# FFN entry rework: two whole gate/up column tiles instead of four, normalisation and block sums moved into the first seven-product pair with its own product order

A Trainium2 kernel in Tile, reviewed for correctness before it was run.

## The reference

~~~python
import jax, jax.numpy as jnp
from jax import lax
import numpy as np
D_MODEL = 1024
BATCH = 1
SEQ = 512
DEPTH = 2
CHUNK = 64
N_A_LAYERS = DEPTH // 2
N_B_LAYERS = DEPTH - N_A_LAYERS
MLA_HEADS = 8
Q_LORA = 384
KV_LORA = 256
NOPE_DIM = 128
ROPE_DIM = 64
V_DIM = 128
ROPE_THETA = 10000.0
Q_BLOCK = 128
B_HEADS = 16
B_HEAD_DIM = 64
LEFT_CHUNKS = 8
BAND = (LEFT_CHUNKS + 1) * CHUNK
MAX_REL = 256
REL_TABLE = MAX_REL + CHUNK
D_FF = -(-8 * D_MODEL // (3 * 256)) * 256
EPS = 1e-6
kernel_name = "yoco_mla_chunked_relbias_swiglu_sandwich"
def rms_norm(x, g):
    xf = x.astype(jnp.float32)
    y = xf * lax.rsqrt(jnp.mean(xf * xf, axis=-1, keepdims=True) + EPS)
    return (y * g.astype(jnp.float32)).astype(x.dtype)
def rope_tables(positions, dtype):
    inv = 1.0 / (ROPE_THETA ** (jnp.arange(0, ROPE_DIM, 2, dtype=jnp.float32) / ROPE_DIM))
    ang = positions.astype(jnp.float32)[..., None] * inv
    return jnp.cos(ang).astype(dtype), jnp.sin(ang).astype(dtype)
def apply_rope(t, cos, sin):
    t1, t2 = jnp.split(t, 2, axis=-1)
    return jnp.concatenate([t1 * cos - t2 * sin, t2 * cos + t1 * sin], axis=-1)
def swiglu(h, w_gate, w_up, w_down):
    return (jax.nn.silu(h @ w_gate) * (h @ w_up)) @ w_down
def mla_mixer(h, cos, sin, w_a, g_q, w_uq, g_kv, w_ukv, w_o):
    B, S, _ = h.shape
    a = h @ w_a
    cq, ckv, kr = jnp.split(a, [Q_LORA, Q_LORA + KV_LORA], axis=-1)
    q = (rms_norm(cq, g_q) @ w_uq).reshape(B, S, MLA_HEADS, NOPE_DIM + ROPE_DIM)
    q_nope = q[..., :NOPE_DIM]
    q_rope = apply_rope(q[..., NOPE_DIM:], cos[:, :, None], sin[:, :, None])
    kv = (rms_norm(ckv, g_kv) @ w_ukv).reshape(B, S, MLA_HEADS, NOPE_DIM + V_DIM)
    k_nope, v = kv[..., :NOPE_DIM], kv[..., NOPE_DIM:]
    k_rope = apply_rope(kr, cos, sin)
    scale = (NOPE_DIM + ROPE_DIM) ** -0.5
    n_blk = S // Q_BLOCK
    key_chunk = jnp.arange(S) // CHUNK
    def to_blocks(t):
        return jnp.moveaxis(t.reshape(B, n_blk, Q_BLOCK, *t.shape[2:]), 1, 0)
    def block_attn(args):
        qn, qr, blk = args
        s = (jnp.einsum('bqhd,bkhd->bhqk', qn, k_nope, preferred_element_type=jnp.float32)
             + jnp.einsum('bqhr,bkr->bhqk', qr, k_rope, preferred_element_type=jnp.float32)) * scale
        q_chunk = (blk * Q_BLOCK + jnp.arange(Q_BLOCK)) // CHUNK
        mask = key_chunk[None, :] <= q_chunk[:, None]
        s = jnp.where(mask[None, None], s, -jnp.inf)
        p = jax.nn.softmax(s, axis=-1).astype(v.dtype)
        return jnp.einsum('bhqk,bkhd->bqhd', p, v)
    o = lax.map(block_attn, (to_blocks(q_nope), to_blocks(q_rope), jnp.arange(n_blk)))
    o = jnp.moveaxis(o, 0, 1).reshape(B, S, MLA_HEADS * V_DIM)
    return o @ w_o
def gather_band(t):
    B, S = t.shape[:2]
    n_c = S // CHUNK
    tp = jnp.pad(t, ((0, 0), (LEFT_CHUNKS * CHUNK, 0), (0, 0), (0, 0)))
    tp = tp.reshape(B, n_c + LEFT_CHUNKS, CHUNK, *t.shape[2:])
    band = jnp.stack([tp[:, j:j + n_c] for j in range(LEFT_CHUNKS + 1)], axis=2)
    return band.reshape(B, n_c, BAND, *t.shape[2:])
def shared_kv(x, g_src, w_kv):
    B, S, _ = x.shape
    kv = (rms_norm(x, g_src) @ w_kv).reshape(B, S, 2, B_HEADS, B_HEAD_DIM)
    return gather_band(kv[:, :, 0]), gather_band(kv[:, :, 1])
def chunked_mixer(h, k_band, v_band, w_q, rel_table, w_o):
    B, S, _ = h.shape
    n_c = S // CHUNK
    q = (h @ w_q).reshape(B, n_c, CHUNK, B_HEADS, B_HEAD_DIM)
    dist = LEFT_CHUNKS * CHUNK + jnp.arange(CHUNK)[:, None] - jnp.arange(BAND)[None, :]
    idx = jnp.clip(dist, -(CHUNK - 1), MAX_REL) + (CHUNK - 1)
    bias = rel_table.astype(jnp.float32)[:, idx]
    valid = (jnp.arange(n_c)[:, None] - LEFT_CHUNKS + jnp.arange(BAND)[None, :] // CHUNK) >= 0
    s = jnp.einsum('bnqhd,bnkhd->bnhqk', q, k_band, preferred_element_type=jnp.float32)
    s = s * (B_HEAD_DIM ** -0.5) + bias[None, None]
    s = jnp.where(valid[None, :, None, None, :], s, -jnp.inf)
    p = jax.nn.softmax(s, axis=-1).astype(v_band.dtype)
    o = jnp.einsum('bnhqk,bnkhd->bnqhd', p, v_band).reshape(B, S, B_HEADS * B_HEAD_DIM)
    return o @ w_o
def setup_inputs(seed: int = 0) -> dict:
    key = jax.random.key(seed)
    ks = iter(jax.random.split(key, 32))
    f32 = jnp.float32
    def w(shape, fan_in):
        return jax.random.normal(next(ks), shape, f32) * (fan_in ** -0.5)
    def gain(shape):
        return 1.0 + 0.05 * jax.random.normal(next(ks), shape, f32)
    x = jax.random.normal(next(ks), (BATCH, SEQ, D_MODEL), f32)
    offsets = jax.random.randint(next(ks), (BATCH, 1), 0, 4096, dtype=jnp.int32)
    positions = (jnp.arange(SEQ, dtype=jnp.int32)[None, :] + offsets).astype(jnp.int32)
    return {
        "x": x,
        "positions": positions,
        "attn_pre_g": gain((DEPTH, D_MODEL)),
        "attn_post_g": gain((DEPTH, D_MODEL)),
        "ffn_pre_g": gain((DEPTH, D_MODEL)),
        "ffn_post_g": gain((DEPTH, D_MODEL)),
        "ffn_w_gate": w((DEPTH, D_MODEL, D_FF), D_MODEL),
        "ffn_w_up": w((DEPTH, D_MODEL, D_FF), D_MODEL),
        "ffn_w_down": w((DEPTH, D_FF, D_MODEL), D_FF),
        "mla_w_a": w((N_A_LAYERS, D_MODEL, Q_LORA + KV_LORA + ROPE_DIM), D_MODEL),
        "mla_g_q": gain((N_A_LAYERS, Q_LORA)),
        "mla_w_uq": w((N_A_LAYERS, Q_LORA, MLA_HEADS * (NOPE_DIM + ROPE_DIM)), Q_LORA),
        "mla_g_kv": gain((N_A_LAYERS, KV_LORA)),
        "mla_w_ukv": w((N_A_LAYERS, KV_LORA, MLA_HEADS * (NOPE_DIM + V_DIM)), KV_LORA),
        "mla_w_o": w((N_A_LAYERS, MLA_HEADS * V_DIM, D_MODEL), MLA_HEADS * V_DIM),
        "kv_src_g": gain((D_MODEL,)),
        "w_kv_shared": w((D_MODEL, 2 * B_HEADS * B_HEAD_DIM), D_MODEL),
        "b_w_q": w((N_B_LAYERS, D_MODEL, B_HEADS * B_HEAD_DIM), D_MODEL),
        "b_rel_table": 0.2 * jax.random.normal(next(ks), (N_B_LAYERS, B_HEADS, REL_TABLE), f32),
        "b_w_o": w((N_B_LAYERS, B_HEADS * B_HEAD_DIM, D_MODEL), B_HEADS * B_HEAD_DIM),
    }
def reference(x, positions, attn_pre_g, attn_post_g, ffn_pre_g, ffn_post_g,
              ffn_w_gate, ffn_w_up, ffn_w_down,
              mla_w_a, mla_g_q, mla_w_uq, mla_g_kv, mla_w_ukv, mla_w_o,
              kv_src_g, w_kv_shared, b_w_q, b_rel_table, b_w_o):
    cos, sin = rope_tables(positions, x.dtype)
    k_band = v_band = None
    for layer in range(DEPTH):
        h = rms_norm(x, attn_pre_g[layer])
        if layer < N_A_LAYERS:
            a = layer
            y = mla_mixer(h, cos, sin, mla_w_a[a], mla_g_q[a], mla_w_uq[a],
                          mla_g_kv[a], mla_w_ukv[a], mla_w_o[a])
        else:
            b = layer - N_A_LAYERS
            y = chunked_mixer(h, k_band, v_band, b_w_q[b], b_rel_table[b], b_w_o[b])
        x = x + rms_norm(y, attn_post_g[layer])
        h = rms_norm(x, ffn_pre_g[layer])
        f = swiglu(h, ffn_w_gate[layer], ffn_w_up[layer], ffn_w_down[layer])
        x = x + rms_norm(f, ffn_post_g[layer])
        if layer == N_A_LAYERS - 1:
            k_band, v_band = shared_kv(x, kv_src_g, w_kv_shared)
    return x
_drawn_inputs = setup_inputs
def setup_inputs(seed=0):
    import zlib
    import numpy as np
    out = dict(_drawn_inputs(seed))
    spreads = {}
    factors = {}
    for name, (base, spread) in spreads.items():
        noise = np.random.default_rng([zlib.crc32(name.encode()), seed]).standard_normal(out[name].shape)
        drawn = base * np.exp(spread * noise) if base else spread * noise
        out[name] = __import__('jax').numpy.asarray(drawn.astype(out[name].dtype))
    for name, factor in factors.items():
        out[name] = (out[name] * factor).astype(out[name].dtype)
    return out
~~~

## The kernel before

This version passed the check below.

Parts that the change does not touch are left out, as marked.

~~~python
import math
from contextlib import ExitStack, contextmanager, nullcontext
import numpy as np
import concourse.bass as bass
import concourse.tile as tile
from concourse import mybir
from concourse.masks import make_identity
from concourse._compat import with_exitstack
F32 = mybir.dt.float32
F32R = mybir.dt.float32r
I32 = mybir.dt.int32
AF = mybir.ActivationFunctionType
OP = mybir.AluOpType
AX = mybir.AxisListType
PSUM = bass.MemoryType.PSUM
D, S, P = 1024, 512, 128
KT = D // P
CHUNK = 64
H_A, NOPE, ROPE, VD = 8, 128, 64, 128
QL, KVL = 384, 256
H_B, HD = 16, 64
MAX_REL = 256
FF = 2816
NF = FF // P
N_WHOLE = 4
EPS = 1e-6
BIG = 1e30
NQT = S // P
INV_FREQ = [float.fromhex(v) for v in """
0x1.0000000000000p+0 0x1.7ff2220000000p-1 0x1.1feb340000000p-1 0x1.afd1360000000p-2
0x1.43d1360000000p-2 0x1.e5a8460000000p-3 0x1.6c310e0000000p-3 0x1.111aee0000000p-3
0x1.99999a0000000p-4 0x1.33281a0000000p-4 0x1.ccab840000000p-5 0x1.59742a0000000p-5
0x1.030dc60000000p-5 0x1.84869e0000000p-6 0x1.235a720000000p-6 0x1.b4f7e40000000p-7
0x1.47ae140000000p-7 0x1.eb73600000000p-8 0x1.7089380000000p-8 0x1.145cee0000000p-8
# ... lines 35 to 39 left out
def _cut(v):
    hi = round(v * 1024.0) / 1024.0
    return hi, float(np.float32(v - hi))
def _reduced(n):
    from fractions import Fraction
# ... lines 45 to 47 left out
P_HI, P_LO = _cut(_PI2)
C20_HI, C20_LO = _cut(_reduced(2**20))
C10_HI, C10_LO = _cut(_reduced(2**10))
MAGIC = 1.5 * 2.0**23
@with_exitstack
def trunk(ctx: ExitStack, tc: tile.TileContext, a, out):
    nc = tc.nc
    V = nc.vector
    consts = ctx.enter_context(tc.tile_pool(name="consts", bufs=1))
    up = ctx.enter_context(tc.tile_pool(name="up", bufs=1))
    wp = ctx.enter_context(tc.tile_pool(name="wp", bufs=1))
    sp = ctx.enter_context(tc.tile_pool(name="sp", bufs=12))
    ps = ctx.enter_context(tc.tile_pool(name="ps", bufs=1, space=PSUM))
    NU = 39
# ... lines 62 to 66 left out
    def U(dt=F32, name="u"):
        return up.tile([P, S], dt, tag="u", name=name_(name), bufs=NU)
    def phase(name):
        return tc.tile_pool(name=name, bufs=1, reuse_waits="tile")
    def bank(tag="mm", name="b"):
        return ps.tile([P, S], F32, tag=tag, name=name_(name), bufs={"mm": 4, "s": 2, "t": 2}[tag])
    def small(name="sm"):
        return sp.tile([P, 4], F32, tag="small", name=name_(name))
    ALL = slice(0, S)
    HALF = (slice(0, S // 2), slice(S // 2, S))
    LO, HI = slice(0, 64), slice(64, 128)
    gains = consts.tile([P, a["gains"].shape[1]], F32, name="gains")
    nc.scalar.dma_start(gains, a["gains"])
    zero = consts.tile([P, 1], F32, name="zero")
# ... lines 81 to 87 left out
    ident = consts.tile([P, P], F32, name="ident")
    make_identity(nc, ident)
    mhalf = consts.tile([P, 4], F32, name="mhalf")
    nc.gpsimd.memset(mhalf, -0.5)
    ones = consts.tile([P, 1], F32, name="ones")
    nc.gpsimd.memset(ones, 1.0)
    hpi = consts.tile([P, 1], F32, name="hpi")
# ... lines 95 to 97 left out
    G_APRE, G_APOST, G_FPRE, G_FPOST = (0, 1), (2, 3), (4, 5), (6, 7)
# ... lines 99 to 106 left out
        tc.cur_priority -= n
        yield
        tc.cur_priority += n
    def split(dst_hi, dst_lo, src):
        return (nc.scalar.copy(dst_hi, src),
                V.tensor_tensor(dst_lo, src, dst_hi.bitcast(F32), op=OP.subtract))
    def split_scaled(dst_hi, dst_lo, src, col):
        return (nc.scalar.activation(dst_hi, src, AF.Copy, scale=col),
                V.scalar_tensor_tensor(dst_lo, src, col, dst_hi.bitcast(F32), op0=OP.mult, op1=OP.subtract))
    class Pair:
        def __init__(self, src):
            self.src, self.raw, self.then, self.made = src, {}, None, False
        def tile(self, n, pool_=wp, tag="raw", bufs=5):
            t = pool_.tile([P, 1024], F32, tag=tag, name=name_("raw"), bufs=bufs)
            nc.sync.dma_start(t, self.src[n])
            return t
        def begin(self):
            r, self.made = self.raw, True
            r[0] = r[3] = r[6] = self.tile(2, wide[0], "sum", 2)
            r[4] = self.tile(2, wide[0], "sum2", 2)
            for j, n in ((0, 3), (4, 0)):
                with tc.issue_after(last_pow[0].ins):
                    nc.gpsimd.dma_start(r[j], self.src[n], accum_op=OP.add)
        def load(self, j):
            if j == 0:
                if not self.made:
                    self.raw[4] = self.tile(2, wide[0], "sum2", 2)
                self.raw[5] = self.tile(3)
            elif j in (1, 2):
                self.raw[j] = self.tile(j - 1)
        def sums(self, j):
            def plus(t, x, y):
                V.tensor_tensor(t, x, y, op=OP.add)
            r = self.raw
            if j == 0 and not self.made:
                r[0] = r[3] = r[6] = wide[0].tile([P, 1024], F32, tag="sum", name=name_("raw"), bufs=2)
                plus(r[0], r[4], r[5])
            elif j in (3, 6):
                plus(r[j], r[j], r[j // 3])
            elif j == 4 and not self.made:
                plus(r[4], r[4], r[1])
            elif j == 1 and self.then:
                self.then.begin()
    wide = [None]
    class Down:
        A11, A22, A12, E1, E2, E3, E6 = range(7)
        TILES = -(-NF // 4)
        PLAN = {**{s: (3, e) for e, s in enumerate((9, 11, 13, 15, 17, 19))},
                **{s: (4, e) for e, s in enumerate((14, 16, 20, 22, 24, 26))}}
        def __init__(self, src):
            self.src, self.at = src, {}
# ... lines 158 to 160 left out
        def load(self, j, i):
            if j in (self.A11, self.A22):
                self.fetch(j, i, 3 if j else 0, (("raw",) * 5 + ("sum",), ("sum", "sum2", "sum2", "u", "u", "u"))[j][i])
            elif j == self.A12:
                self.fetch("a21", i, 2, "h")
                self.fetch(j, i, 1, "u")
        def fetch(self, to, i, q, tag):
            n, src = self.width(i), self.src[q, i]
            if tag in ("u", "h"):
                parts = []
                for c in range(0, n, S):
                    t = U(name="wd") if tag == "u" else wide[0].tile([P, S], F32, tag="h", name=name_("wd"), bufs=2 * NF - 4)
                    nc.sync.dma_start(t, src[:, c:c + S])
                    parts.append(t)
            else:
                t = (wp if tag == "raw" else wide[0]).tile([P, 1024], F32, tag=tag, name=name_("raw"),
                                                           bufs=5 if tag == "raw" else 2)
                nc.sync.dma_start(t[:, :n], src[:, :n])
                parts = [t[:, :n]]
# ... lines 180 to 187 left out
        def sums(self, j, i):
            j, e = self.PLAN.get(self.TILES * j + i, (None, 0))
            if j == self.E1:
                self.plus(j, e, "a21", self.A22)
                t = self.at[self.E3, e] = self.at["a21", e]
                for c, p in enumerate(t):
                    nc.gpsimd.dma_start(p, self.src[0, e, :, c * S:c * S + S], accum_op=OP.add)
            elif j == self.E2:
                self.plus(j, e, self.E1, self.A11)
                t = self.at[self.E6, e] = self.at[self.A12, e]
                for c, p in enumerate(t):
                    nc.gpsimd.dma_start(p, self.at[j, e][0][:, c * S:c * S + S], accum_op=OP.add)
    class Feed:
        def __init__(self):
            self.plan, self.raw, self.ready, self.pos, self.room = [], [], [], 0, {}
            self.behind, self.gate, self.low = {}, None, None
        def add(self, src, n, gain=None, room=None):
            self.plan.append((src, n, gain, room))
        def add_pairs(self, src):
            n = src.shape[0]
            pairs = [Pair(src[p]) for p in range(n)]
            for p, pair in enumerate(pairs):
                pair.then = pairs[p + 1] if p + 1 < n else None
                for j in range(7):
                    self.plan.append((pair, 1024, j, None))
        def add_down(self, src):
            d = Down(src)
            for j in range(7):
                for i in range(d.TILES):
                    self.plan.append((d, d.width(i), (j, i), None))
        def load(self, i):
            while len(self.raw) <= min(i, len(self.plan) - 1):
                src, n, j, _ = self.plan[len(self.raw)]
                if isinstance(src, Down):
                    src.load(*j)
                    self.raw.append(None)
                    continue
                if isinstance(src, Pair):
                    src.load(j)
                    self.raw.append(None)
                    continue
                t = wp.tile([P, 1024], F32, tag="raw", name=name_("raw"), bufs=5)
                if self.gate is not None:
                    nc.gpsimd.tensor_copy(t[:1, :1], self.gate[:1, :1])
                nc.sync.dma_start(t[:, :n], src[:, :n])
                self.raw.append(t)
        def split(self, i):
            while len(self.ready) <= min(i, len(self.plan) - 1):
                j = len(self.ready)
                self.load(j + 2)
                raw, (src, n, gain, room) = self.raw[j], self.plan[j]
                for f in range(j, min(j + 8, len(self.plan))):
                    if f < j + 5 and isinstance(self.plan[f][0], Pair) or isinstance(self.plan[f][0], Down):
                        self.load(f)
                if isinstance(src, Down):
                    src.sums(*gain)
                    raw = src.at[gain]
# ... lines 245 to 254 left out
                if room is None:
                    at_ = 24 if isinstance(src, Pair) else 0
                    pieces = [tuple(wp.tile([P, 1152], F32R, tag=t, name=name_("w" + t), bufs=3)[:, at_:at_ + 1024]
# ... lines 258 to 281 left out
                self.ready.append(at)
        def next(self, n, ahead=True):
            i = self.pos
            self.pos += 1
            assert self.plan[i][1] == n
            self.split(i + int(ahead))
            return self.ready[i]
        def ahead(self, n=0):
            self.split(self.pos + n)
    feed = Feed()
# ... lines 292 to 294 left out
    def mm3(o, l, r, start, stop):
# ... lines 296 to 298 left out
        return last_mm[0]
    def proj(n_out, n_k, kc, rhs, banks, ahead=True):
        cols = n_out * P
        for c in range(0, n_k, kc):
            m = min(kc, n_k - c)
            w = feed.next(m * cols, ahead)
            for kk in range(m):
# ... lines 306 to 309 left out
                for j in range(n_out):
                    mm3(banks[j], w(kk * cols + j * P, P), rhs[c + kk], c + kk == 0, c + kk == n_k - 1)
                    yield True
    def run(gen):
        for _ in gen:
            pass
    def some(gen, n):
        last = None
        for _ in range(n):
# ... lines 319 to 342 left out
    class Sum:
# ... lines 344 to 346 left out
        def add(self, src, h=None):
# ... lines 348 to 365 left out
            return ins
        def total(self, h=None, ahead=0):
            t = bank("t", "tot")
            q = range(NQT) if h is None else (2 * h, 2 * h + 1)
# ... lines 370 to 375 left out
    last_pow = [None]
    def rstd(v):
        r = small("r")[:, :v.shape[1]]
        last_pow[0] = nc.gpsimd.tensor_tensor(r, v, mhalf[:, :v.shape[1]], op=OP.pow)
# ... lines 380 to 389 left out
    def spread(col, first=0):
# ... lines 391 to 394 left out
        return b
    def spread_sb(col):
        b = spread(col)
        o = U(name="bc")
        nc.scalar.copy(o, b)
        return o
    def sums_ring(n):
        ring = [pool[0].tile([P, 32], F32, tag=f"sums{i}", name=name_("sums"), bufs=1) for i in range(n)]
# ... lines 403 to 405 left out
    def spread_dma(sums, i, m):
        t = pool[0].tile([P, 32], F32, tag="sumt", name=f"sumt_{i}", bufs=2)
# ... lines 408 to 417 left out
    class Head:
# ... lines 419 to 433 left out
        def turn(self, qt):
            if self.pt is None:
                self.pt = [pool[0].tile([P, NQT, S], F32R, tag=t, name=name_(t), bufs=n)
# ... lines 437 to 445 left out
    def attention(n_heads, start, fill, first, units, after, pace=()):
# ... lines 447 to 462 left out
        for i in range(slots + 3):
# ... lines 464 to 477 left out
            if 2 <= i < slots + 2:
                t, qt = divmod(i - 2, NQT)
                heads[t].turn(qt)
            if after:
                scaled(i)
            weave(first + rate * (i + 1))
        scaled(slots + 3)
    class Post:
        def __init__(self, gain, make=U, op=OP.add):
            self.gain, self.make, self.sum, self.y, self.r = gain, make, Sum(make), [], {}
            self.op = op
        def keep(self, b, k, c):
# ... lines 490 to 492 left out
        def add(self, b):
            self.keep(b, len(self.y), ALL)
            self.sum.add(b)
        def half(self, h, k, banks):
            for b in banks:
                ins = self.sum.add(b[:, HALF[h]], h)
            for i, b in enumerate(banks):
                self.keep(b[:, HALF[h]], k + i, HALF[h])
            return ins
        def add_half(self, h, banks, rest, n1, n2, end=None):
            with first(40):
                ins = self.half(h, KT - len(banks), banks)
            with behind(end):
                at = some(rest, n1)
            with behind(end and at):
                v = self.sum.total(h, 200)
            with first(200):
                r = rstd(v)
                fence = V.tensor_copy(small("f")[:, :v.shape[1]], r),
            for n in range(len(feed.ready), len(feed.ready) + 6):
                feed.behind[n] = fence
            at = some(rest, n2)
            with behind(end and at):
                self.r[h] = spread(r, 2 * h)
        def finish(self, b):
            t = [bank("s", "tot") for _ in range(2)]
            sq = self.make(name="sq")
            for src in (self.sum.acc, sq):
                if src is sq:
                    nc.scalar.activation(sq[:, HALF[1]], b[:, HALF[1]], AF.Square, scale=self.sum.scale)
                for i in range(2):
                    nc.tensor.matmul(t[i][:, :1], src[:, (2 + i) * P:(3 + i) * P], ones,
                                     start=src is not sq, stop=src is sq)
            self.keep(b[:, HALF[1]], KT - 1, HALF[1])
            v = small("v")[:, :2]
            for i in range(2):
                V.tensor_copy(v[:, i:i + 1], t[i][:, :1])
            self.r[1] = spread(rstd(v), 2)
        def apply(self, x, h, each, to=None):
            c = HALF[h]
# ... lines 533 to 548 left out
    def out_proj(rhs, n_k, post, have, n_last, late):
# ... lines 550 to 563 left out
        def half(h, i, b):
# ... lines 565 to 567 left out
            for c in chunks[::-1] if h and end else chunks:
                size = min(kc, n_k - c * kc)
                if not h:
                    ws[i, c] = feed.next(size * m * P, not end or c + 1 < len(chunks))
                for kk in range(size):
                    n += 1
# ... lines 574 to 576 left out
                if h and end and c >= len(chunks) - 2:
                    feed.ahead(len(chunks) - 1 - c)
        b = end = None
        for h in range(2):
            k = KT - sum(last)
            for i, m in enumerate(last):
                first_ = late and not h and not i
                before, b = b, [bank("s"), bank()] if first_ else [bank() for _ in range(m)]
                rest = half(h, i, b)
                if first_:
                    some(rest, 6)
                    for t in late:
                        run(t)
                if h and not i:
                    post.add_half(0, before, rest, 9, 11 if late else 8, end if late else None)
                elif i:
                    if not h:
                        some(rest, 2)
                    post.half(h, k - last[i - 1], before)
                end = weave(rest, 2 if first_ else 4)
                k += m
            if not h:
                feed.ahead(3)
        return b
    class Split:
        def __init__(self, x, gain, make=U):
            self.x, self.gain, self.xs, self.sum = x, gain, [], Sum(make)
        def each(self, k, h):
            c = HALF[h]
            if len(self.xs) <= k:
                self.xs.append((U(F32R, "xh"), U(F32R, "xl")))
            t = cut(self.xs[k], c)
            if self.gain is None:
                return split(*t, self.x[k][:, c])
            return split_scaled(*t, self.x[k][:, c], g(self.gain, k))
        def squares(self, h):
            for k in range(KT):
                self.sum.add(self.x[k][:, HALF[h]], h)
    KC = {2: 4, 1: 8}
    GROUPS = {KT: (2, 2, 2, 2)}
# ... lines 617 to 622 left out
            at += m
        if in_turn:
            chunks[1:3] = chunks[2:0:-1]
        for chunk in chunks:
            feed.add(*chunk)
    w_o = [{2 * i: a["w_o"][l, i] for i in range(4)} for l in range(2)]
    def plan_ffn(i):
        for c in range(4):
            feed.add(a["w_gu0"][i, c], 1024, room="h")
        for f in range(N_WHOLE - 2):
            for c in range(2):
                feed.add(a["w_gu"][i, f, c], 1024)
        feed.add_pairs(a["w_pair"][i])
        feed.add_down(a["w_down"][i])
    for k in range(KT):
        feed.add(a["w_akv"][k], 384)
    for k in range(KT // 2):
        feed.add(a["w_aq"][k], 768)
    feed.add(a["w_uv"][0], 1024)
    feed.add(a["w_uqr"][0], 768)
    feed.add(a["w_qk"][0], 640)
# ... lines 644 to 685 left out
    inv = consts.tile([P, 1], F32, name="inv")
# ... lines 687 to 786 left out
    nsq = consts.tile([P, 4], F32, name="nsq")
# ... lines 788 to 790 left out
    def A(name):
        return pool[0].tile([P, S], F32R, tag="a", name=name_(name), bufs=15)
    va = [pool[0].tile([P, 2, D], F32R, tag="v", name=f"va{tt}", bufs=4) for tt in range(NQT)]
    mask = pool[0].tile([P, S], F32, tag="mask", name="mask", bufs=1)
# ... lines 795 to 896 left out
    def start_a(h):
# ... lines 898 to 907 left out
        def pv(pth, ptl):
# ... lines 909 to 921 left out
            rw = spread_dma(sums, h, 1) if far else None
            def rest():
                V.tensor_tensor(of, of, rw if far else spread(s_), op=OP.mult)
                oh, ol = U(F32R, "oh"), U(F32R, "ol")
# ... lines 926 to 935 left out
    def ffn(i, x_src, osp, firsts, late=()):
        hp = tc.tile_pool(name=f"ffn{i}", bufs=1, reuse_waits="tile")
# ... lines 938 to 940 left out
        def H(dt=F32, name="h"):
            return hp.tile([P, S], dt, tag="h", name=name_(name), bufs=2 * NF - 4)
        feed.room["h"] = halves_of(lambda: H(F32R, "wh"))
        x = fetch(x_src)
        post = Post(G_APOST[i], H)
        last = out_proj(osp, KT, post, firsts, 2, late)
        sx = Split(x, G_FPRE[i], H)
        xs = sx.xs
        banks = [bank(), bank(), bank("s"), bank("s")]
        ws = []
        def half(h):
            for c in range(4):
                if not h:
                    ws.append(feed.next(1024))
                for k in (2 * c, 2 * c + 1):
                    for j in range(4):
                        mm3(banks[j][:, HALF[h]], ws[c]((k % 2) * S + j * P, P), cut(xs[k], HALF[h]),
                            k == 0, k == KT - 1)
                        yield
        rest = half(0)
        post.apply(x, 0, sx.each)
        post.add_half(1, last, rest, 9, 14)
        run(rest)
        sx.squares(0)
        post.apply(x, 1, sx.each)
        run(half(1))
        sx.squares(1)
        for k in range(KT):
            nc.sync.dma_start(a["mid"][:, k], x[k])
        tb = []
        more = blocks_of(x, G_FPRE[i], H, tb)
        next(more)
        b = [bank(), bank()]
        rest = proj(2, KT, 4, xs, b)
        some(rest, 3)
        v = sx.sum.total()
        r = rstd(v)
        eps = sp.tile([P, 4], F32, tag="eps", name=f"eps_{i}", bufs=1)
        V.tensor_scalar(eps, v, EPS, None, op0=OP.mult)
        some(rest, 7)
        rb = spread_sb(r)
        next(more)
        banks.extend(b)
        hid = Hidden(H)
        for f in range(N_WHOLE):
            if f < 3:
                b = banks[2 * f:2 * f + 2]
                if f == 2:
                    run(rest)
            else:
                b = [bank(), bank()]
                run(proj(2, KT, 4, xs, b))
            t = U(name="gt")
            V.tensor_tensor(t, b[0], rb, op=OP.mult)
            nc.scalar.activation(t, t, AF.Silu)
            h = hid.room()
            V.scalar_tensor_tensor(h, t, -1.0, b[1], op0=OP.mult, op1=OP.mult)
            hid.add(h)
            if f == 1:
                next(more)
        products(xs, tb, rb, hid, by_tokens(H) if i else None)
        post = (AfterLast if i else After)(i, eps, H)
        down(hid, post)
        st.close()
        return post
    def rows_of(tt):
        return out[tt * P:(tt + 1) * P]
    def by_tokens(make):
        for k in range(KT):
            x = make(name="x")
# ... lines 1011 to 1020 left out
    class Hidden:
# ... lines 1022 to 1025 left out
        STEPS = [(j, i) for j in range(7) for i in range(Down.TILES)]
        def ahead(self, n):
            while len(self.ready) <= min(n, len(self.STEPS) - 1):
                j, i = self.STEPS[len(self.ready)]
# ... lines 1030 to 1035 left out
                self.ready.append((h, l))
        def room(self):
            self.n += 1
            return (U if self.n > NF - 2 else self.make)(name="hd")
        def add(self, h):
# ... lines 1041 to 1062 left out
            for j, t, w in ((Down.E1, 0, 0), (Down.E2, 1, 1), (Down.E3, 2, 2), (Down.A22, 3, 3)):
                if self.n == NF:
                    self.pieces[j].append([m[w]])
                elif o:
                    self.pieces[j].append([self.two[t]])
    def down(hid, post):
        al, ga = [bank(name="al") for _ in range(2)], [bank(name="ga") for _ in range(2)]
        be, de = [bank("s", "be") for _ in range(2)], [bank("t", "de") for _ in range(2)]
# ... lines 1071 to 1117 left out
    class After:
        def __init__(self, layer, eps, make):
            self.layer, self.eps, self.make = layer, eps, make
            self.y = [[None] * NQT for _ in range(2)]
            self.ss = [sp.tile([P, 4], F32, tag=f"ss{o}", name=f"ss{o}_{layer}", bufs=1) for o in range(2)]
            self.v = sp.tile([P, 4], F32, tag="ssv", name=f"ssv_{layer}", bufs=1)
            self.x, self.later = None, []
        GROUPS = ((0,), (1,), (2,), (3,), (4, 5))
        USE = {Down.A11: (True, 0, 0), Down.A12: (False, 0, 0), Down.A22: (True, 1, 0), Down.E1: (True, 1, 1),
# ... lines 1127 to 1143 left out
        def whole(self, o, i):
            pass
        def product(self, j, banks):
            if j == Down.E3:
                with first(60):
                    self.rstd(0)
                self.rest(lambda: [self.plus(1, 2 + e, banks[e]) for e in range(2)])
            elif j == Down.E6:
                with first(200):
                    self.rstd(1)
        def rest(self, do):
            self.later.insert(0, do)
        def rstd(self, h):
            self.power(2 * h, 2)
        def power(self, i, n):
# ... lines 1159 to 1180 left out
        def during(self, j, i):
# ... lines 1182 to 1187 left out
            elif j == Down.E6 and self.later:
                self.later.pop(0)()
        def turn(self, h):
            c = HALF[h]
            for k in range(0, KT, 2):
# ... lines 1193 to 1204 left out
    class AfterLast(After):
        def __init__(self, layer, eps, make):
            super().__init__(layer, eps, make)
            self.g, self.xt, self.r = [], {}, {}
        GROUPS = ((0,), (1,), (2,), (3, 4, 5))
        def during(self, j, i):
# ... lines 1211 to 1217 left out
            if j == Down.A11 and i == 0:
# ... lines 1219 to 1223 left out
                V.tensor_scalar(self.g[0], self.g[0], -1.0, None, op0=OP.mult)
        def rest(self, do):
            self.later.append(do)
        def whole(self, o, i):
            if not o or i >= 2:
                self.gained(o, i)
            if i >= 2 and not o:
                self.r[i] = self.factor(i, 1)
                if i == 2:
                    self.plus_x(1, 2, nc.sync)
                    self.plus_x(0, 2, nc.scalar)
        def gained(self, o, i):
            t = U(name="yg")
            V.tensor_tensor(t, self.y[o][i], self.g[o], op=OP.mult)
            self.y[o][i] = t
        def rstd(self, h):
            if not h:
                return self.power(0, 2)
            with tc.issue_after(self.summed.ins):
# ... lines 1243 to 1247 left out
                t = self.y[o][i]
                nc.scalar.activation(t, t, AF.Copy, scale=r)
                nc.gpsimd.dma_start(rows_of(i)[:, o * S:o * S + S], t, accum_op=OP.add)
        def plus_x(self, o, i, *queues):
            t, n = self.y[o][i], S // len(queues)
            for k, queue in enumerate(queues):
                c = slice(k * n, k * n + n)
                V.scalar_tensor_tensor(t[:, c], t[:, c], self.r[i], self.xt[i][o][:, c], op0=OP.mult, op1=OP.add)
                queue.dma_start(rows_of(i)[:, o * S:o * S + S][:, c], t[:, c])
    def products(xs, tb, rb, hid, aside=None):
        K2 = KT // 2
        moving = [[cut(tb[k][0], A0) for k in range(K2)], [cut(xs[k], A0) for k in range(K2)],
                  [cut(xs[k + K2], A0) for k in range(K2)], [cut(tb[k][0], A1) for k in range(K2)],
                  [cut(tb[k][1], A0) for k in range(K2)], [cut(tb[k][1], A1) for k in range(K2)],
                  [cut(xs[k + K2], A1) for k in range(K2)]]
        pairs = (NF - N_WHOLE) // 2
        for p in range(pairs):
            al, ga = [], []
            be = [bank("t" if p % 2 else "s", "be") for _ in range(2)]
            gate = [U(name="gt") for _ in range(2)]
            up_ = [U(name="ut") for _ in range(2)]
            for j in range(7):
                if aside is not None and p and j in (0, 1, 3, 5):
                    next(aside, None)
                w = feed.next(1024, 2)
                if p + 1 == pairs and j >= 4:
                    hid.ahead(j // 5)
                if j == 1:
                    al = [bank(name="al") for _ in range(2)]
                if j == 2:
                    ga = [bank(name="ga") for _ in range(2)]
                to = (be, al, ga, al, al, al, be)[j]
                for e in range(2):
# ... lines 1281 to 1288 left out
                    if j == 0:
                        nc.scalar.copy(u[:, A1], o)
                    elif j == 1:
                        nc.scalar.copy(t[:, A0], o)
                    elif j == 2:
                        V.tensor_tensor(t[:, A0], t[:, A0], o, op=OP.add)
                    elif j == 3:
                        nc.scalar.copy(t[:, A1], o)
                    elif j == 4:
                        V.tensor_tensor(u[:, A1], o, u[:, A1], op=OP.add)
                    elif j == 5:
                        nc.scalar.copy(u[:, A0], o)
                    else:
                        V.tensor_tensor(t[:, A1], t[:, A1], o, op=OP.add)
                        V.tensor_tensor(t, t, rb, op=OP.mult)
                        nc.scalar.activation(t, t, AF.Silu)
                        h = hid.room()
                        V.tensor_tensor(h, t, u, op=OP.mult)
                        hid.add(h)
    post = ffn(0, a["x"], osp, firsts)
    st = ExitStack()
    pool[0] = st.enter_context(phase("att1"))
    def in_pth():
        t = pool[0].tile([P, NQT, S], F32R, tag="pth", name=name_("wv"), bufs=2)
        return [(t[:, 0], t[:, 2]), (t[:, 1], t[:, 3])]
    feed.room["p"] = in_pth
    vb = [pool[0].tile([P, H_B, 2, HD], F32R, tag="v", name=f"vb{tt}", bufs=4) for tt in range(NQT)]
    x, sx = post.x, post.split
    xs = sx.xs
    def v_mm(b, w, k, tt):
        return mm3(b, cut(xs[k], slice(tt * P, (tt + 1) * P)), w((k % 2) * S, S), k == 0, k == KT - 1)
    def v_split(b, c, tt):
        bv = b.rearrange("p (h d) -> p h d", d=HD)
# ... lines 1322 to 1324 left out
    def v_half(h):
        for c in range(4):
            if not h:
                ws.append(feed.next(1024))
            for k in (2 * c, 2 * c + 1):
                for tt in (2 * h, 2 * h + 1):
                    yield v_mm(b0[tt], ws[c], k, tt)
    rest = v_half(0)
    at = feed.pos
    feed.behind[at + 2] = feed.behind[at + 3] = (post.summed,)
    ins = some(rest, 12)
# ... lines 1336 to 1344 left out
    rtk = consts.tile([P, 4], F32, name="rtk")
# ... lines 1346 to 1349 left out
    L = rel.shape[1]
    def bias(h):
        bt = biases[h] = pool[0].tile([P, S], F32, tag="bias", name=f"bias_{h}", bufs=3)
        nc.sync.dma_start(bt, bass.AP(tensor=rel.tensor, offset=rel.offset + h * L, ap=[[1, P], [1, S]]))
        nc.gpsimd.memset(bt[:64, :64], -BIG)
    def fill_b():
        for pr in range(H_B // 2):
            q1, k1, k2 = (pool[0].tile([P, 2, S], F32R, tag="st", name=f"{n}_{pr}", bufs=6) for n in ("q1", "k1", "k2"))
# ... lines 1358 to 1402 left out
    def start_b(h):
# ... lines 1404 to 1415 left out
        def pv(pth, ptl):
# ... lines 1417 to 1430 left out
            if e:
# ... lines 1432 to 1435 left out
                else:
                    rw = U(name="rw")
                    for j in range(2):
                        nc.scalar.copy(rw.rearrange("p (i e d) -> p i e d", e=2, d=HD)[:, :, j],
                                       s_[:, j * NQT:(j + 1) * NQT].unsqueeze(2).to_broadcast([P, NQT, HD]))
            def rest():
                r = rw
                if pr >= H_B // 2 - 2:
# ... lines 1444 to 1475 left out
    ffn(1, a["keep"], osp, firsts, late)
def _chunks(w, cols, kc):
    k = w.shape[0] // P
    t = w[:, cols].reshape(k, P, len(cols)).transpose(1, 0, 2)
# ... lines 1480 to 1485 left out
def _layout(i):
# ... lines 1487 to 1492 left out
    o["inv_freq"] = np.tile(np.array(INV_FREQ, np.float32), 4)[:, None]
    vec = [i["attn_pre_g"][0], i["attn_pre_g"][1], i["attn_post_g"][0], i["attn_post_g"][1],
           i["ffn_pre_g"][0], i["ffn_pre_g"][1], i["ffn_post_g"][0], i["ffn_post_g"][1]]
    qk = np.stack([feat(i["attn_pre_g"][1]), feat(i["kv_src_g"])], axis=2).reshape(P, -1)
    o["gains"] = c(np.concatenate([feat(v) for v in vec] + [feat(i["mla_g_q"][0]), feat(i["mla_g_kv"][0]), qk], axis=1))
    wa = i["mla_w_a"][0]
    kr = QL + KVL
    t1, t2 = r(kr, kr + 32), r(kr + 32, kr + 64)
    o["w_akv"] = _chunks(wa, np.concatenate([r(QL, kr), t1, t2, t2, t1]), 1)
    o["w_aq"] = _chunks(wa, r(QL), 2)
    uq, ukv = i["mla_w_uq"][0], i["mla_w_ukv"][0]
    hd = NOPE + ROPE
    o["w_uqr"] = np.stack([_chunks(uq, np.concatenate(
        [r(h * hd + NOPE + 32 * p, h * hd + NOPE + 32 * p + 32) for p in range(2) for h in range(4 * f, 4 * f + 4)]), 3)[0]
        for f in range(2)])
    kv = NOPE + VD
    o["w_qk"] = np.stack([np.concatenate([_chunks(uq, r(h * hd, h * hd + NOPE), 3)[0],
                                          _chunks(ukv, r(h * kv, h * kv + NOPE), 2)[0]], axis=1) for h in range(H_A)])
    vc = np.concatenate([r(h * kv + NOPE, (h + 1) * kv) for h in range(H_A)])
    o["w_uv"] = np.stack([_chunks(ukv, vc[j * S:(j + 1) * S], 2)[0] for j in range(2)])
    pair = lambda w: np.stack([_chunks(w, r(j * 256, j * 256 + 256), 4) for j in range(4)])
    o["w_o"] = np.stack([pair(i["mla_w_o"][0]), pair(i["b_w_o"][0])])
    wd = [i["ffn_w_down"][l].reshape(NF // 2, 2, P, 2, S) for l in range(2)]
    wd = [np.concatenate([w, np.zeros_like(w[:1])]).reshape(-1, 2, 2, P, 2, S) for w in wd]
    o["w_down"] = np.stack([np.stack([w[:, :, q % 2, :, q // 2].transpose(0, 2, 1, 3).reshape(-1, P, 1024)
                                      for q in range(4)]) for w in wd])
    o["g_last"] = i["ffn_post_g"][1][None]
    gu = [np.concatenate([i["ffn_w_gate"][l], i["ffn_w_up"][l]], axis=1) for l in range(2)]
    fc = lambda f: np.concatenate([r(f * P, f * P + P), r(FF + f * P, FF + f * P + P)])
    o["w_gu0"] = np.stack([_chunks(gu[l], np.concatenate([fc(0), fc(1)]), 2) for l in range(2)])
    o["w_gu"] = np.stack([np.stack([_chunks(gu[l], fc(f), 4) for f in range(2, N_WHOLE)]) for l in range(2)])
    quarter = lambda w, f: _chunks(w, r(f * P, f * P + P), 4)
    o["w_pair"] = np.stack([np.stack([np.stack([np.concatenate([quarter(i[w][l], f)[c] for f in (p, p + 1)], axis=1)
                                                for w in ("ffn_w_gate", "ffn_w_up") for c in range(2)])
                                      for p in range(N_WHOLE, NF, 2)]) for l in range(2)])
    wkv, wq = i["w_kv_shared"], i["b_w_q"][0]
    o["w_v"] = np.stack([_chunks(wkv, r(D + j * S, D + (j + 1) * S), 2) for j in range(2)])
    o["w_qkb"] = np.stack([np.stack([_chunks(w, r(j * P, j * P + P), KT)[0] for w in (wq, wkv)])
                           for j in range(H_B // 2)])
    w = np.clip(r(S + P - 1) - CHUNK, 0, MAX_REL + CHUNK - 1)
    o["rel"] = c(i["b_rel_table"][0][:, w])
    return o
def kernel(**inputs):
    import concourse.bacc as bacc
    from concourse.bass_utils import run_bass_kernel_spmd
    inputs = {k: np.asarray(v) for k, v in inputs.items()}
    nc = bacc.Bacc("TRN2", target_bir_lowering=False, num_devices=1, dynamic_dma_scratch_size=1024)
    arrays, aps = {}, {}
    for name, v in _layout(inputs).items():
        v = np.ascontiguousarray(v)
        arrays[f"in_{name}"] = v
        aps[name] = nc.dram_tensor(f"in_{name}", v.shape, mybir.dt.from_np(v.dtype), kind="ExternalInput").ap()
    out = nc.dram_tensor("out_x", (S, D), F32, kind="ExternalOutput").ap()
    aps["rot"] = nc.dram_tensor("rot", (3, 32, S), F32, kind="Internal").ap()
    aps["mid"] = nc.dram_tensor("mid", (P, KT, S), F32, kind="Internal").ap()
    aps["inv"] = nc.dram_tensor("inv", (H_A + H_B // 2, 32, P), F32, kind="Internal").ap()
    aps["keep"] = nc.dram_tensor("keep", (P, KT, S), F32, kind="Internal").ap()
    with tile.TileContext(nc) as tc:
        trunk(tc, aps, out)
    r = run_bass_kernel_spmd(nc, [arrays], core_ids=[0])
    return np.ascontiguousarray(np.asarray(r.results[0]["out_x"]))[None]
~~~

## The change

The change sends two more FFN column tiles per layer through the seven-product scheme, so ten pairs replace nine and the `w_gu` weights disappear. The two remaining whole tiles are copied from PSUM to SBUF and finished later. Squares, rstd, its broadcast and the block sums of x become a `side` generator stepped between the products of the first pair. That pair starts with products 1 and 2, which need only x, and its weight sums begin earlier, inside the output projection.

~~~diff
--- before.py
+++ after.py
@@ -21,9 +21,9 @@
 H_B, HD = 16, 64
 MAX_REL = 256
 FF = 2816
 NF = FF // P
-N_WHOLE = 4
+N_WHOLE = 2
 EPS = 1e-6
 BIG = 1e30
 NQT = S // P
 INV_FREQ = [float.fromhex(v) for v in """
@@ -112,11 +112,12 @@
                 V.tensor_tensor(dst_lo, src, dst_hi.bitcast(F32), op=OP.subtract))
     def split_scaled(dst_hi, dst_lo, src, col):
         return (nc.scalar.activation(dst_hi, src, AF.Copy, scale=col),
                 V.scalar_tensor_tensor(dst_lo, src, col, dst_hi.bitcast(F32), op0=OP.mult, op1=OP.subtract))
+    FIRST_TURN = (1, 2, 0, 3, 4, 5, 6)
     class Pair:
         def __init__(self, src):
-            self.src, self.raw, self.then, self.made = src, {}, None, False
+            self.src, self.raw, self.then, self.made, self.turn = src, {}, None, False, range(7)
         def tile(self, n, pool_=wp, tag="raw", bufs=5):
             t = pool_.tile([P, 1024], F32, tag=tag, name=name_("raw"), bufs=bufs)
             nc.sync.dma_start(t, self.src[n])
             return t
@@ -144,9 +145,9 @@
             elif j in (3, 6):
                 plus(r[j], r[j], r[j // 3])
             elif j == 4 and not self.made:
                 plus(r[4], r[4], r[1])
-            elif j == 1 and self.then:
+            if j == (3 if self.turn[0] else 1) and self.then:
                 self.then.begin()
     wide = [None]
     class Down:
         A11, A22, A12, E1, E2, E3, E6 = range(7)
@@ -207,9 +208,11 @@
             n = src.shape[0]
             pairs = [Pair(src[p]) for p in range(n)]
             for p, pair in enumerate(pairs):
                 pair.then = pairs[p + 1] if p + 1 < n else None
-                for j in range(7):
+                if not p:
+                    pair.turn = FIRST_TURN
+                for j in pair.turn:
                     self.plan.append((pair, 1024, j, None))
         def add_down(self, src):
             d = Down(src)
             for j in range(7):
@@ -508,8 +511,10 @@
                 v = self.sum.total(h, 200)
             with first(200):
                 r = rstd(v)
                 fence = V.tensor_copy(small("f")[:, :v.shape[1]], r),
+            if not h:
+                next(p for p, *_ in feed.plan[feed.pos:] if isinstance(p, Pair)).begin()
             for n in range(len(feed.ready), len(feed.ready) + 6):
                 feed.behind[n] = fence
             at = some(rest, n2)
             with behind(end and at):
@@ -595,9 +600,9 @@
                     post.half(h, k - last[i - 1], before)
                 end = weave(rest, 2 if first_ else 4)
                 k += m
             if not h:
-                feed.ahead(3)
+                feed.ahead(5)
         return b
     class Split:
         def __init__(self, x, gain, make=U):
             self.x, self.gain, self.xs, self.sum = x, gain, [], Sum(make)
@@ -628,11 +633,8 @@
     w_o = [{2 * i: a["w_o"][l, i] for i in range(4)} for l in range(2)]
     def plan_ffn(i):
         for c in range(4):
             feed.add(a["w_gu0"][i, c], 1024, room="h")
-        for f in range(N_WHOLE - 2):
-            for c in range(2):
-                feed.add(a["w_gu"][i, f, c], 1024)
         feed.add_pairs(a["w_pair"][i])
         feed.add_down(a["w_down"][i])
     for k in range(KT):
         feed.add(a["w_akv"][k], 384)
@@ -960,46 +962,45 @@
         rest = half(0)
         post.apply(x, 0, sx.each)
         post.add_half(1, last, rest, 9, 14)
         run(rest)
-        sx.squares(0)
         post.apply(x, 1, sx.each)
         run(half(1))
-        sx.squares(1)
         for k in range(KT):
             nc.sync.dma_start(a["mid"][:, k], x[k])
-        tb = []
+        kept = []
+        for b in banks:
+            kept.append(H(name="fu"))
+            nc.scalar.copy(kept[-1], b)
+        tb, hid = [], Hidden(H)
         more = blocks_of(x, G_FPRE[i], H, tb)
-        next(more)
-        b = [bank(), bank()]
-        rest = proj(2, KT, 4, xs, b)
-        some(rest, 3)
-        v = sx.sum.total()
-        r = rstd(v)
         eps = sp.tile([P, 4], F32, tag="eps", name=f"eps_{i}", bufs=1)
-        V.tensor_scalar(eps, v, EPS, None, op0=OP.mult)
-        some(rest, 7)
-        rb = spread_sb(r)
-        next(more)
-        banks.extend(b)
-        hid = Hidden(H)
-        for f in range(N_WHOLE):
-            if f < 3:
-                b = banks[2 * f:2 * f + 2]
-                if f == 2:
-                    run(rest)
-            else:
-                b = [bank(), bank()]
-                run(proj(2, KT, 4, xs, b))
-            t = U(name="gt")
-            V.tensor_tensor(t, b[0], rb, op=OP.mult)
-            nc.scalar.activation(t, t, AF.Silu)
-            h = hid.room()
-            V.scalar_tensor_tensor(h, t, -1.0, b[1], op0=OP.mult, op1=OP.mult)
-            hid.add(h)
-            if f == 1:
-                next(more)
-        products(xs, tb, rb, hid, by_tokens(H) if i else None)
+        rb = []
+        def side():
+            next(more)
+            yield
+            next(more)
+            yield
+            sx.squares(0)
+            yield
+            next(more)
+            yield
+            sx.squares(1)
+            yield
+            v = sx.sum.total()
+            r = rstd(v)
+            V.tensor_scalar(eps, v, EPS, None, op0=OP.mult)
+            yield
+            rb.append(spread_sb(r))
+            for f in range(N_WHOLE):
+                t, u = kept[2 * f:2 * f + 2]
+                V.tensor_tensor(t, t, rb[0], op=OP.mult)
+                nc.scalar.activation(t, t, AF.Silu)
+                h = hid.room()
+                V.scalar_tensor_tensor(h, t, -1.0, u, op0=OP.mult, op1=OP.mult)
+                hid.add(h)
+            yield
+        products(xs, tb, rb, hid, side(), by_tokens(H) if i else None)
         post = (AfterLast if i else After)(i, eps, H)
         down(hid, post)
         st.close()
         return post
@@ -1253,10 +1254,11 @@
             for k, queue in enumerate(queues):
                 c = slice(k * n, k * n + n)
                 V.scalar_tensor_tensor(t[:, c], t[:, c], self.r[i], self.xt[i][o][:, c], op0=OP.mult, op1=OP.add)
                 queue.dma_start(rows_of(i)[:, o * S:o * S + S][:, c], t[:, c])
-    def products(xs, tb, rb, hid, aside=None):
+    def products(xs, tb, rb, hid, side, aside=None):
         K2 = KT // 2
+        next(side)
         moving = [[cut(tb[k][0], A0) for k in range(K2)], [cut(xs[k], A0) for k in range(K2)],
                   [cut(xs[k + K2], A0) for k in range(K2)], [cut(tb[k][0], A1) for k in range(K2)],
                   [cut(tb[k][1], A0) for k in range(K2)], [cut(tb[k][1], A1) for k in range(K2)],
                   [cut(xs[k + K2], A1) for k in range(K2)]]
@@ -1265,9 +1267,11 @@
             al, ga = [], []
             be = [bank("t" if p % 2 else "s", "be") for _ in range(2)]
             gate = [U(name="gt") for _ in range(2)]
             up_ = [U(name="ut") for _ in range(2)]
-            for j in range(7):
+            for j in (range(7) if p else FIRST_TURN):
+                if not p and j != 1:
+                    next(side)
                 if aside is not None and p and j in (0, 1, 3, 5):
                     next(aside, None)
                 w = feed.next(1024, 2)
                 if p + 1 == pairs and j >= 4:
@@ -1299,9 +1303,9 @@
                     elif j == 5:
                         nc.scalar.copy(u[:, A0], o)
                     else:
                         V.tensor_tensor(t[:, A1], t[:, A1], o, op=OP.add)
-                        V.tensor_tensor(t, t, rb, op=OP.mult)
+                        V.tensor_tensor(t, t, rb[0], op=OP.mult)
                         nc.scalar.activation(t, t, AF.Silu)
                         h = hid.room()
                         V.tensor_tensor(h, t, u, op=OP.mult)
                         hid.add(h)
@@ -1519,9 +1523,8 @@
     o["g_last"] = i["ffn_post_g"][1][None]
     gu = [np.concatenate([i["ffn_w_gate"][l], i["ffn_w_up"][l]], axis=1) for l in range(2)]
     fc = lambda f: np.concatenate([r(f * P, f * P + P), r(FF + f * P, FF + f * P + P)])
     o["w_gu0"] = np.stack([_chunks(gu[l], np.concatenate([fc(0), fc(1)]), 2) for l in range(2)])
-    o["w_gu"] = np.stack([np.stack([_chunks(gu[l], fc(f), 4) for f in range(2, N_WHOLE)]) for l in range(2)])
     quarter = lambda w, f: _chunks(w, r(f * P, f * P + P), 4)
     o["w_pair"] = np.stack([np.stack([np.stack([np.concatenate([quarter(i[w][l], f)[c] for f in (p, p + 1)], axis=1)
                                                 for w in ("ffn_w_gate", "ffn_w_up") for c in range(2)])
                                       for p in range(N_WHOLE, NF, 2)]) for l in range(2)])
~~~

## The check

The check is the build for the chip, then a run in the instruction-level simulator with its race detector on. The run must end, and the outputs must be finite and agree with the reference within bounds. The ways it can end:

A. it passes
B. a data race: two accesses to the same memory (SBUF, PSUM or DRAM) that nothing orders, a PSUM bank conflict among them
C. a semaphore race: a wait that different increments can meet, or an increment or clear that is not ordered with a wait and can change what the wait sees
D. deadlock or hang: instructions wait on each other for ever, whether the build finds the cycle, the simulator stops, or the run times out
E. NaN or inf turns up in an output or on the way
F. wrong values: finite, but they differ from the reference by more than the check allows
G. a read of memory that was never written or still holds another tile's data, or an access out of bounds
H. the build refuses the kernel: no space, an operand or instruction that the hardware rules do not allow, or a check of the builder such as low-precision accumulation
I. the chip stops the program with an error

## The review, before the run

**Product order (1, 2, 0, 3, 4, 5, 6).** The targets are `(be, al, ga, al, al, al, be)[j]`.
- `al` opens at 1 and grows at 3, 4 and 5. `be` opens at 0 and grows at 6. `ga` is used only at 2.
- Evacuation 2 adds to `t[:, A0]` written by 1. Evacuation 4 adds to `u[:, A1]` written by 0. Evacuation 6 adds to `t[:, A1]` written by 3.
- The new order keeps every one of these before-relations, and `al`, `ga`, `be` are separate banks.

**Weight sums in place.** `r[0]`, `r[3]` and `r[6]` are one tile. The plan splits 0, then adds `r[1]` at 3, then `r[2]` at 6. Both raws are loaded earlier, so the values match those of the other pairs.

**begin() against load(0).** Let G be the first `w_gu0` index, so pair 0 occupies G+4 to G+10.
- `feed.ahead(5)` runs at the end of half 0. At split G+2 the lookahead `f < j + 5` reaches G+6 and calls `load(0)` while `made` is false, which fills a "sum2" tile.
- `add_half(0)` then calls `begin()`, which replaces `raw[4]`. The first tile is an orphan.
- Pair 1 repeats this: split G+7 loads G+11 just before `sums(3)` calls its `begin()`.
- Each orphan costs a DMA and a slot for a while. With two "sum2" slots the order is orphan, pair 0, orphan, pair 1; an orphan frees on its own DMA, so there is no cycle.
- `sums(0)` for pair 0 comes at split G+6, in `products`, after `begin()`, so `made` is true and the accumulated tiles are used.

**Later triggers.** `3 if self.turn[0] else 1` gives 3 for pair 0 and 1 for `range(7)`. Each pair begins exactly once.

**Weight slots.** G+4 and G+5 are now split before the second half of the output projection, with three slots per tag. They may wait for `w_o` chunks, but those need no later tile of that tag. In `products`, lookahead 2 plus the current tile makes three. Raw tiles of pair 0 number three of five.

**Generator counts.** `side` yields seven times. `products` steps it once before `moving` and six times for `j != 1`. The last step, at j = 6, fills `rb` before `rb[0]` is read. `eps` is written at j = 5, before `After` is built.

**PSUM banks.** The four whole banks (two "mm", two "s") are copied to `kept` and released. Pair 0 takes four "mm" and two "s". The sum uses "t". The broadcast cannot be in "s" or "mm", because the earlier version held all of those while it ran. Pair 1 takes "t" after both are done.

**H and U tiles.** At the start of pair 0, H holds `kept` 4, the tiles that `blocks_of` makes there (about 16, temporaries included) and a few for squares, out of 40. `kept` is freed before hidden tiles pile up, so the late peak is unchanged. Of its 39 slots, U uses 8 for x, 16 for xs, 4 for gate and up, and 1 for `rb`, besides the `tb` tiles, and x lives longer.

**Layout.** `w_pair` ranges over `N_WHOLE` to `NF`, ten entries, matching `pairs = 10`. `w_gu0` column order gives gate and up in `kept[2f]` and `kept[2f+1]`. Hidden tiles are made in feature order. The sign stays negative in both paths, and up stays unscaled, as `eps` expects.

**Extra step of `aside`.** `next(aside, None)` tolerates the four added calls.

**Numerics.** One more pair per layer uses arithmetic already accepted for nine.

**Least trusted.** `moving` is built after only one `next(more)`, whereas all three parts were formerly done. This needs every `tb[k][0]` and `tb[k][1]` to exist after the first part, and block `tb[k][0]`, A0 to be written by the second, since j = 0 precedes the third. The body of `blocks_of` is not shown. The explicit `next(side)` before `moving`, and two parts placed ahead of j = 0, fit such a generator. All three parts precede j = 3, 4 and 5.

A 0.80, B 0.02, C 0.01, D 0.06, E 0.01, F 0.03, G 0.03, H 0.03, I 0.01

Forecast: A

## The result

The version passed the check.

## An earlier try

An earlier version of this change deadlocked:

~~~text
DeadlockException: Deadlock detected!
Tile raw_951_5189 (needed by I-5190, InstDMACopy from kernel.py::179) is waiting for a slot of tag 'sum2' of pool 'ffn0' (bufs=2); all of that tag's slots are held by raw_525_2177, raw_946_5151.
Tile raw_941_5112 (needed by I-5113, InstDMACopy from kernel.py::179) is waiting for a slot of tag 'sum' of pool 'ffn0' (bufs=2); all of that tag's slots are held by raw_524_2175, raw_938_5080.
Tile raw_1172_6191 (needed by I-6192, InstDMACopy from kernel.py::235) is waiting for a slot of tag 'raw' of pool 'wp' (bufs=5); all of that tag's slots are held by raw_911_4897, raw_914_4929, raw_925_4979, raw_928_5011, raw_933_5046.
If the tiles on a line above must be live at the same time, raise bufs= for their tag or give some of them another tag.
  line 1553, in kernel: with tile.TileContext(nc) as tc:
~~~

From that version to this one:

~~~diff
--- before.py
+++ after.py
@@ -204,19 +204,19 @@
             self.behind, self.gate, self.low = {}, None, None
         def add(self, src, n, gain=None, room=None):
             self.plan.append((src, n, gain, room))
         def add_pairs(self, src):
             n = src.shape[0]
             pairs = [Pair(src[p]) for p in range(n)]
             for p, pair in enumerate(pairs):
                 pair.then = pairs[p + 1] if p + 1 < n else None
                 if not p:
-                    self.pair, pair.turn = pair, FIRST_TURN
+                    pair.turn = FIRST_TURN
                 for j in pair.turn:
                     self.plan.append((pair, 1024, j, None))
         def add_down(self, src):
             d = Down(src)
             for j in range(7):
                 for i in range(d.TILES):
                     self.plan.append((d, d.width(i), (j, i), None))
         def load(self, i):
             while len(self.raw) <= min(i, len(self.plan) - 1):
@@ -506,20 +506,20 @@
             with first(40):
                 ins = self.half(h, KT - len(banks), banks)
             with behind(end):
                 at = some(rest, n1)
             with behind(end and at):
                 v = self.sum.total(h, 200)
             with first(200):
                 r = rstd(v)
                 fence = V.tensor_copy(small("f")[:, :v.shape[1]], r),
-            if not feed.pair.made:
-                feed.pair.begin()
+            if not h:
+                next(p for p, *_ in feed.plan[feed.pos:] if isinstance(p, Pair)).begin()
             for n in range(len(feed.ready), len(feed.ready) + 6):
                 feed.behind[n] = fence
             at = some(rest, n2)
             with behind(end and at):
                 self.r[h] = spread(r, 2 * h)
         def finish(self, b):
             t = [bank("s", "tot") for _ in range(2)]
             sq = self.make(name="sq")
             for src in (self.sum.acc, sq):
~~~

## Which parts matter

Each of these was run through the same check:

- the change without its part at lines 148 to 211 (from `elif j == 1 and self.then:`) of the kernel before: gave wrong values ("output 0 (1, 512, 1024): relative error 5.415e-01 (under 2e-2 is asked for); farthest at (0, 287, 479): -3.533712387084961 for 3.1468238830566406")
- the change without its part at lines 512 to 599 (from `for n in range(len(feed.ready), len(feed.ready) + 6):`) of the kernel before: passed the check

## Why

**Which pair begins early.** `add_half(0)` runs `next(p for p, *_ in feed.plan[feed.pos:] if isinstance(p, Pair)).begin()`. The search starts at the feed's position, so it returns the running layer's first pair. `begin()` takes one "sum" and one "sum2" tile from `wide[0]`, each with `bufs=2`.

The earlier try called `feed.pair.begin()`, where each `add_pairs` overwrote `self.pair`. If both layers are planned before the first FFN runs, that field names layer 1's pair. The planning calls are not printed, but the message fits.

In code order by tile number:
- `raw_524` ("sum") and `raw_525` ("sum2") come first, in `begin()`'s order.
- The five "raw" holders and `raw_938`, `raw_941`, `raw_946`, `raw_951` follow. Their tags run raw ×5, sum, sum, sum2, sum2, the order `Down.load` lists for A11 and A22.
- `raw_1172` comes last.

`Down` needs both slots of both tags. `raw_941` waits behind `raw_524` and `raw_938`; `raw_951` waits behind `raw_525` and `raw_946`. On this reading `raw_524` and `raw_525` are freed only by layer 1's products, which come later in the code. `raw_1172` then waits for the five "raw" tiles.

**One order on both sides.** The plan uses `pair.turn = FIRST_TURN` for the first pair, and `products` uses `range(7) if p else FIRST_TURN`. Without lines 148 to 211 the plan falls back to 0..6, so products 1, 2 and 0 of pair 0 get the weights of 0, 1 and 2. That run gave relative error 5.415e-01. All seven entries of a pair are 1024 wide, so `assert self.plan[i][1] == n` cannot see the swap. That part also holds the new trigger; the run does not separate the two, but by reading only the order changes values.

**Early start is optional.** Without lines 512 to 599, which hold the early `begin()` and `feed.ahead(5)`, the kernel passed. `made` then stays false, `sums(0)` forms `r[4] + r[5]`, and `sums(4)` adds `r[1]`: the same sums by another route. Whether the early start saves time is not shown.

**An orphan tile.** At split G+2, with G the first `w_gu0` entry, the lookahead reaches G+6 and `load(0)` writes a "sum2" tile that `begin()` then replaces in `raw[4]`. Nothing else uses it, so its slot frees after its own DMA. The cost is one wasted load here, and by the same reading one more at split G+7, where the lookahead reaches pair 1's `load(0)` before `sums(3)` begins that pair.

**Generator steps.** `side` yields seven times and is stepped once before `moving` and six times for `j != 1`. The last step opens the trip j = 6, so `rb` is filled before `V.tensor_tensor(t, t, rb[0], op=OP.mult)`, and hidden tiles 0 and 1 are added before pair 0's. Stepping it at the end of that trip would read an empty `rb` at build (not run).

**Banks.** The four whole banks are copied to `kept`, which lets pair 0 reuse "mm" and "s". Tile orders the reuse. In the old code every "mm" and "s" bank was live at `spread_sb`, so the broadcast must use "t", which pair 0 leaves free.

**Not settled.** `blocks_of`, `Sum` and `Hidden` are partly unprinted, so when each part of `tb` is written rests on the pass alone. Whether trigger 3 is needed in place of 1 for the first pair was not run.

## On a chip

The pass settles build, ordering and values in the simulator, not time on a chip, and nothing shown measures the gain of the new order. The early `begin()` puts accumulating DMAs on the gpsimd queue; the Trainium skill's page "SBUF — State Buffer" says descriptor generation for such DMAs stalls while VectorE runs a two-port mode, so how early the sums land is open.

## The review in hindsight

The forecast was right. The deciding steps were the bank relations under the order (1, 2, 0, 3, 4, 5, 6), the count of seven `side` steps with `rb` filled at j = 6, and the tracing of the orphan "sum2" tile to a slot that frees on its own DMA.

Two points were passed over. "`add_half(0)` then calls `begin()`, which replaces `raw[4]`" takes for granted that the search returns the running layer's first pair. That choice was exactly the fault of the earlier try, and one look at `feed.plan[feed.pos:]` closes it.

The review also checked PSUM targets for the new order but never said outright that the plan and `products` must name the same order, or that the width assert would not catch a difference. The run without lines 148 to 211 shows how much hangs on that.

The least trusted place, `moving` built after one `next(more)`, was a fair choice given that `blocks_of` is left out; it held.

## What to carry to other kernels

When a change makes a prefetch start earlier, check which object the call selects at that moment: a single field overwritten while several layers are planned may name a later layer, whose tiles then hold this layer's slots. When consumption order changes, confirm that the feed's plan and the consuming loop use the same order; a check on widths misses a permutation of equal-width pieces; here the comparison of values showed it.
